# A change to a kernel

A Trainium2 kernel in raw Bass. Each change is traced through the code before it is run; then its result is given, and at the end why.

## The inputs

From the reference program:

~~~python
D_MODEL = 2048
BATCH = 1
SEQ = 256
DEPTH = 2
N_MIXERS = 2
GRID_W = 64
NORM_EPS = 1e-6
MLSTM_HEADS = 4
MLSTM_V_DIM = D_MODEL // MLSTM_HEADS
MLSTM_QK_DIM = MLSTM_V_DIM // 2
MLSTM_CHUNK = 128
MLSTM_F_BIAS_LO = 3.0
MLSTM_F_BIAS_HI = 6.0
MLSTM_IN = 2 * MLSTM_HEADS * MLSTM_QK_DIM + 2 * MLSTM_HEADS * MLSTM_V_DIM + 4 * MLSTM_HEADS
ATTN_HEAD_DIM = 128
ATTN_Q_HEADS = D_MODEL // ATTN_HEAD_DIM
ATTN_KV_HEADS = 4
ATTN_GROUPS = ATTN_Q_HEADS // ATTN_KV_HEADS
ATTN_Q_BLOCK = 128
ROPE_THETA = 10000.0
ATTN_IN = (ATTN_Q_HEADS + 2 * ATTN_KV_HEADS) * ATTN_HEAD_DIM
PEER_HEADS = 8
PEER_N_KEYS = 128
PEER_EXPERTS = PEER_N_KEYS ** 2
PEER_TOPK = 16
PEER_QUERY_DIM = 256
PEER_HALF = PEER_QUERY_DIM // 2
PEER_TOKEN_BLOCK = 128
PEER_V_SCALE = PEER_HEADS ** -0.5
kernel_name = "hybrid_mlstm_axialgqa_peer_encoder"
_drawn_inputs = setup_inputs
def setup_inputs(seed: int = 0) -> dict:
    key = jax.random.key(seed)
    ks = jax.random.split(key, 17)
    n_a = (DEPTH + N_MIXERS - 1) // N_MIXERS
    n_b = DEPTH // N_MIXERS
    f32 = jnp.float32
    nrm = lambda k, shape, scale: jax.random.normal(k, shape, f32) * scale
    gain = lambda k, shape: 1.0 + 0.05 * jax.random.normal(k, shape, f32)
    nq = ATTN_Q_HEADS * ATTN_HEAD_DIM
    f_bias = jnp.linspace(MLSTM_F_BIAS_LO, MLSTM_F_BIAS_HI, MLSTM_HEADS, dtype=f32)
    base = jnp.array([0.0, 1.0, 0.0, 1.0], f32)[:, None] * f_bias[None, :]
    return {
        'x': nrm(ks[0], (BATCH, SEQ, D_MODEL), 1.0),
        'ln_mix': gain(ks[1], (DEPTH, D_MODEL)),
        'ln_ffn': gain(ks[2], (DEPTH, D_MODEL)),
        'mlstm_w_in': nrm(ks[3], (n_a, D_MODEL, MLSTM_IN), D_MODEL ** -0.5),
        'mlstm_gate_bias': base[None] + nrm(ks[4], (n_a, 4, MLSTM_HEADS), 0.1),
        'mlstm_head_norm': gain(ks[5], (n_a, MLSTM_HEADS, MLSTM_V_DIM)),
        'mlstm_w_out': nrm(ks[6], (n_a, MLSTM_HEADS * MLSTM_V_DIM, D_MODEL), (MLSTM_HEADS * MLSTM_V_DIM) ** -0.5),
        'attn_w_in': nrm(ks[7], (n_b, D_MODEL, ATTN_IN), D_MODEL ** -0.5),
        'attn_q_norm': gain(ks[8], (n_b, ATTN_HEAD_DIM)),
        'attn_k_norm': gain(ks[9], (n_b, ATTN_HEAD_DIM)),
        'attn_w_out': nrm(ks[10], (n_b, nq, D_MODEL), nq ** -0.5),
        'peer_wq': nrm(ks[11], (DEPTH, D_MODEL, PEER_HEADS * PEER_QUERY_DIM), D_MODEL ** -0.5),
        'peer_k1': nrm(ks[12], (DEPTH, PEER_N_KEYS, PEER_HALF), PEER_HALF ** -0.5),
        'peer_k2': nrm(ks[13], (DEPTH, PEER_N_KEYS, PEER_HALF), PEER_HALF ** -0.5),
        'peer_u': nrm(ks[14], (DEPTH, PEER_EXPERTS, D_MODEL), D_MODEL ** -0.5),
        'peer_v': nrm(ks[15], (DEPTH, PEER_EXPERTS, D_MODEL), PEER_V_SCALE),
    }
def setup_inputs(seed=0):
    import zlib
    import numpy as np
    out = dict(_drawn_inputs(seed))
    spreads = {}
    factors = {'attn_q_norm': 4.857, 'attn_k_norm': 4.643}
    for name, (base, spread) in spreads.items():
        noise = np.random.default_rng([zlib.crc32(name.encode()), seed]).standard_normal(out[name].shape)
        drawn = base * np.exp(spread * noise) if base else spread * noise
        out[name] = __import__('jax').numpy.asarray(drawn.astype(out[name].dtype))
    for name, factor in factors.items():
        out[name] = (out[name] * factor).astype(out[name].dtype)
    return out
~~~

## The kernel

This version passes the check below. Parts that the changes do not touch are left out, as marked.

~~~python
import concourse.bass as bass
from concourse import mybir
# ... lines 3 to 8 stand in the diff
AX = mybir.AxisListType
P = 128
GRID_W = 64
EPS = 1e-6
# ... lines 13 to 16 left out
C_ID, C_IOTA, C_POW = 0, 128, 144
# ... lines 18 to 23 left out
C_TRI, C_ONES, C_MASK, C_SEL = (C_KEPT + m for m in (M_TRI, M_ONES, M_MASK, M_SEL))
C_ALL = C_KEPT + M_ALL
def constants():
# ... lines 27 to 33 left out
    for d in range(2):
        for b in range(2):
            t = (b * P + r)[:, None]
            seen = (s[None, :] <= t) if d == 0 else (s[None, :] >= t)
            at = C_MASK + (2 * d + b) * 256
# ... lines 39 to 54 left out
        self.eng, self.sem, self.n, self.loop = eng, sem, 0, 0
    def did(self, ins):
        self.n += 1
        ins.then_inc(self.sem, 1)
        return self.loop + self.n
    def need(self, count):
        self.eng.wait_ge(self.sem, count)
def trunk_kernel(nc, consts, x, ln_mix, ln_ffn, m_w_in, m_gate_bias, m_head_norm, m_w_out,
                 a_w_in, a_q_norm, a_k_norm, a_w_out, wq, k1T, k2T, u_tab, v_tab, out):
    D = x.shape[-1]
    KT = D // P
    NB = x.shape[1] // P
    T = NB * P
    M_HEADS, M_V = m_head_norm.shape[1:]
    M_QK = M_V // 2
    NQK, NV = M_HEADS * M_QK, M_HEADS * M_V
    DH = a_q_norm.shape[-1]
    A_HEADS = a_w_out.shape[1] // DH
    A_KV = (a_w_in.shape[2] // DH - A_HEADS) // 2
    HEADS = wq.shape[2] // (2 * P)
    TOPK = 16
    CH = 512
    QK = KT // 4
    SLOT = QK * CH
    NU, NVS = 4, 8
    UNITS = NB * HEADS
    assert SLOT == D and NB == 2 and T == 256 and M_V == CH and DH == P
# ... lines 82 to 94 stand in the diff
        bias = sb("bias", 16)
        small = sb("small", 40)
        keysT = sb("keysT", 2 * P)
        qkgain = sb("qkgain", 2 * P)
        ident = const[:, C_ID:C_ID + P]
        tri = [shared[:, M_TRI + d * P:M_TRI + (d + 1) * P] for d in range(2)]
        ones = shared[:, M_ONES:M_ONES + P]
        iota = const[:, C_IOTA:C_IOTA + 16]
# ... lines 103 to 108 stand in the diff
        u_rows, v_rows = (t.rearrange("l e d -> (l e) d") for t in (u_tab, v_tab))
        banks = [ctx.enter_context(nc.psum_tensor(f"bank{i}", [P, CH], F32)) for i in range(8)]
        acc, trb, mis = banks[0:4], banks[4:6], banks[6:8]
        consts_in, shared_in, gain_in = sem("consts_in"), sem("shared_in"), sem("gain_in")
        x_in = [sem("x_in0"), sem("x_in1")]
        keys_in, wg_in, qkg_in = sem("keys_in"), sem("wg_in"), sem("qkg_in")
        dve_done, act_done = sem("dve_done"), sem("act_done")
# ... lines 116 to 122 stand in the diff
        gates_full, exp_in, exp_out, ls_ready, cum_full = (sem(n) for n in ("gates_full", "exp_in", "exp_out", "ls_ready", "cum_full"))
        a_ready, bc_full, bc_used = sem("a_ready"), sem("bc_full"), sem("bc_used")
        negm_ready, en_ready, decay_ready = sem("negm_ready"), sem("en_ready"), sem("decay_ready")
# ... lines 126 to 132 stand in the diff
        u_landed = [sem(f"u_landed{s}") for s in range(NU)]
        v_landed = [sem(f"v_landed{s}") for s in range(NVS)]
        u_used = sem("u_used")
        v_used = sem("v_used")
        tanh_in, tanh_out, w_ready, diag_ready = sem("tanh_in"), sem("tanh_out"), sem("w_ready"), sem("diag_ready")
        x_out, stored = sem("x_out"), sem("stored")
        mproj = arena[:, :].rearrange("p (b n) -> p b n", b=NB)
        m_v = mproj[:, :, 2 * NQK:2 * NQK + NV]
# ... lines 141 to 147 stand in the diff
        aT = sb("aT", T, rows=8)
        m_M, m_negM, m_nm, m_en, m_den, m_dn, m_rr = (sb(f"m_stat{i}", 16) for i in range(7))
# ... lines 150 to 154 left out
        a_t1 = arena[:, 8192:9216].rearrange("p (b h d) -> p b h d", b=NB, d=DH)
# ... lines 156 to 162 stand in the diff
        scores_bh = scores.rearrange("p (b r) -> p b r", b=NB)
        wq_slot = [arena[:, (4 + i) * D:(5 + i) * D].rearrange("p (k n) -> p k n", n=2 * P) for i in range(2)]
        taken = [0]
        def tile(cols, dt=F32):
# ... lines 167 to 180 left out
        GR = {}
# ... lines 182 to 191 left out
        def wait_groups(eng, first, n):
            for par in range(2):
                last = max((g for g in range(first, first + n) if g % 2 == par), default=None)
                if last is not None:
                    eng.wait_ge(tr_out[par], last // 2 + 1)
        def copy_group(eng, copy, g, dst, cols=512, rows=P):
            eng.wait_ge(tr_full[g % 2], g // 2 + 1)
            src = trb[g % 2][0:rows, 0:cols]
# ... lines 200 to 208 stand in the diff
        LAST_GROUPS = GROUPS[:-1] + [(k, k + 1) for k in range(TOPK - 4, TOPK)]
        EXTRA = len(LAST_GROUPS) - len(GROUPS)
        W_CH = {"m_in": (0, 12), "m_out": (12, 4), "a_in": (16, 6), "a_out": (22, 4)}
        M_CHUNKS = 16
        ALL_CHUNKS = 26
# ... lines 214 to 219 left out
        def _(sp):
            sp.dma_start(xb[0], x[0, 0:P, :]).then_inc(x_in[0], 16)
            sp.dma_start(const[:, :], consts[:, 0:C_KEPT]).then_inc(consts_in, 16)
            sp.dma_start(xb[1], x[0, P:2 * P, :]).then_inc(x_in[1], 16)
# ... lines 224 to 244 stand in the diff
                    if l:
                        sp.wait_ge(sc_out, HEADS + 1)
                    sp.dma_start(keysT[:, i * P:(i + 1) * P], keys[i][l]).then_inc(keys_in, 16)
# ... lines 248 to 258 left out
            sp.wait_ge(h_ready, 8)
            load_queries(0)
# ... lines 261 to 267 stand in the diff
            for b in range(NB):
                sp.wait_ge(x_out, 4 * (NB + b + 1))
                sp.dma_start(out[0, b * P:(b + 1) * P, :], xb[b]).then_inc(stored, 16)
            sp.wait_ge(stored, 16 * NB)
        @block.gpsimd
        def _(pool):
# ... lines 274 to 278 left out
            def norm(s):
                for b in range(NB):
# ... lines 281 to 287 stand in the diff
                    for par in range(2):
                        gu = pair * 2 + (l * UNITS + par)
# ... lines 290 to 293 left out
                        for k in range(TOPK):
# ... lines 295 to 299 left out
                            ).then_inc(u_landed[k % NU], 16)
                            pool.wait_ge(v_used, gu * TOPK + (k + 1))
                            settle(pool)
                            nc.gpsimd.indirect_dma_start(
# ... lines 304 to 319 stand in the diff
        def _(act):
            st = Steps(act, act_done)
            copy = nc.scalar.copy
            act.sem_inc(acc_out, 4)
# ... lines 324 to 334 left out
            def copy_groups(name, b, dst):
# ... lines 336 to 349 stand in the diff
            for b in range(NB):
# ... lines 351 to 374 stand in the diff
            for i in range(8):
                act.wait_ge(h_full, i + 1)
                b, head = i // 4, i % 4
                nc.scalar.copy(m_h[:, b, head * M_V:(head + 1) * M_V], acc[i % 4][:, :]).then_inc(h_out, 1)
# ... lines 379 to 386 stand in the diff
                    lo, hi = blocks.start, blocks.stop
                    act.wait_ge(rq_full, n + 1)
                    nc.scalar.copy(q_nat[:, lo * 2 * P:hi * 2 * P], mis[0][:, lo * 2 * P:hi * 2 * P]).then_inc(rq_out, 1)
# ... lines 390 to 436 left out
                unit(base + UNITS - 1, False, LAST_GROUPS)
                results(1)
# ... lines 439 to 461 stand in the diff
            for g in range(2):
                if (GR["akT"] + g) % 2 == 0:
                    copy_group(act, copy, GR["akT"] + g, a_kT[:, 2 * g:2 * g + 2, :])
# ... lines 465 to 470 stand in the diff
                    if h >= 2:
                        act.wait_ge(tr_full[(GR["apt"] + h - 2) % 2], (GR["apt"] + h - 2) // 2 + 1)
                    for b in range(NB):
                        nc.scalar.activation(a_P[h % 2][:, b, :], mis[h % 2][:, b * T:(b + 1) * T], ACT.Exp,
                                             bias=a_nmx[:, 2 * (h % 2) + b:2 * (h % 2) + b + 1],
                                             accum_out=a_sum[:, 2 * (h % 2) + b:2 * (h % 2) + b + 1]).then_inc(ap_ready, 1)
                if 1 <= h <= A_HEADS and (GR["apt"] + h - 1) % 2 == 0:
                    if h >= 3:
                        act.wait_ge(o_full, h - 2)
# ... lines 480 to 491 stand in the diff
                pe.wait_ge(xn_ready, 2 * s + b + 1)
                transposes(name, xn[b], b)
            def transposes(name, src, b, ready=None):
                for q in range(4):
                    g = GR[name] + 4 * b + q
                    if ready is not None:
                        pe.wait_ge(ready, 4 * b + q + 1)
                    wait_bank(pe, g)
                    for i in range(4):
                        f = 4 * q + i
# ... lines 502 to 538 stand in the diff
                    pe.wait_ge(wq_landed[i], h * 16 + (l * HEADS * 16 + 16))
                for b in blocks:
                    for k in range(KT):
                        last = mm(mis[0][:, b * 2 * P:(b + 1) * 2 * P], actT[:, k, b * P:(b + 1) * P],
                                  wq_slot[k // 8][:, k % 8, :], start=(k == 0), stop=(k == KT - 1),
                                  skip_group_check=True)
# ... lines 545 to 559 left out
            def next_first(l):
                pe.wait_ge(keys_in, 32 * (l + 1))
                norm(2 * l + 1, f"n{2 * l + 1}", 0)
                router(l, 0, (0,))
            for b in range(NB):
                norm(0, "n0", b)
# ... lines 566 to 575 stand in the diff
                for d in range(2):
                    o = mis[1][:, b * 8 + d * 4:b * 8 + d * 4 + 4]
# ... lines 578 to 583 left out
            for g in range(8):
                wait_bank(pe, GR["qk"] + g)
                for i in range(4):
# ... lines 587 to 593 stand in the diff
                last = tp(trb[GR["a"] % 2][0:8, b * P:(b + 1) * P], ga[:, b * 8:(b + 1) * 8], ident)
            last.then_inc(tr_full[GR["a"] % 2], 1)
            wait_groups(pe, GR["a"], 1)
            for i in range(8):
                if i >= 2:
# ... lines 599 to 605 stand in the diff
                if i >= 2:
# ... lines 607 to 609 left out
                for d in range(M_QK // P):
# ... lines 611 to 623 stand in the diff
            for i in range(8):
# ... lines 625 to 631 left out
                last.then_inc(h_full, 1)
# ... lines 633 to 639 stand in the diff
                        mm(acc[n][:, :], ident, xb[b][:, n * CH:(n + 1) * CH], start=True, stop=False,
                           skip_group_check=True)
# ... lines 642 to 662 left out
                unit(base + UNITS - 1, True)
# ... lines 664 to 670 stand in the diff
                for i in range(4):
# ... lines 672 to 692 left out
            for h in range(A_HEADS + 1):
# ... lines 694 to 703 left out
                if h >= 1:
# ... lines 705 to 709 left out
                    for s in range(NB):
                        last = mm(acc[o % 4][:, 0:T], aproj[:, s, (A_HEADS + A_KV + kv) * P:(A_HEADS + A_KV + kv + 1) * P],
# ... lines 712 to 718 stand in the diff
            v = nc.vector
            st = Steps(dve, dve_done)
            did, need = st.did, st.need
            copy = v.tensor_copy
            dve.sem_inc(u_used, NU)
            dve.sem_inc(w_ready, 4)
            def norm(s, b, gain_no):
                dve.wait_ge(ssq_ready, 2 * s + b + 1)
                v.tensor_scalar(ms[:, b:b + 1], ssq[:, b:b + 1], 1.0 / D, EPS, ALU.mult, ALU.add).then_inc(ms_ready, 1)
                dve.wait_ge(rstd_ready, 2 * s + b + 1)
                dve.wait_ge(gain_in, 16 * (gain_no + 1))
                v.scalar_tensor_tensor(out=xn[b], in0=xb[b], scalar=rstd[:, b:b + 1], in1=gain[:, :],
                                       op0=ALU.mult, op1=ALU.mult).then_inc(xn_ready, 1)
            def copy_groups(name, groups, dst):
                for g in groups:
                    if (GR[name] + g) % 2:
                        copy_group(dve, copy, GR[name] + g, dst(g))
# ... lines 736 to 796 left out
            def add_output(first, l):
                stage, gain_no = 2 * l + 1, 2 * l + 2
                for c in range(4):
                    for b in range(NB):
# ... lines 801 to 807 stand in the diff
                            norm(stage, b, gain_no)
                            copy_groups(f"n{stage}", range(4 * b, 4 * b + 4), norm_dst)
                        if c == 3 and b == 0:
                            topk(l, l * UNITS, 0, l * (HEADS + 1) + 1)
# ... lines 812 to 818 stand in the diff
                                    mis[0][:, 0:32].rearrange("p (b g) -> p b g", b=NB),
# ... lines 820 to 822 left out
            g_i, g_f = g4[:, :, 0, :], g4[:, :, 1, :]
# ... lines 824 to 829 stand in the diff
            need(did(v.tensor_tensor(gz[:, 0:16], ge[:, 0:16], gr[:, 0:16], ALU.mult)))
# ... lines 831 to 847 left out
            for i in range(8):
# ... lines 849 to 855 stand in the diff
            need(st.n)
# ... lines 857 to 859 left out
            for i in range(8):
                head, b = i // 2, i % 2
                dve.wait_ge(s_full, i + 1)
# ... lines 863 to 869 stand in the diff
            need(did(v.scalar_tensor_tensor(out=m_dn[:, :], in0=m_den[:, :], scalar=-1.0, in1=m_den[:, :],
                                            op0=ALU.mult, op1=ALU.max)))
# ... lines 872 to 882 stand in the diff
            dve.wait_ge(gain_in, 32)
            dve.wait_ge(acc_out, 4 + 24)
# ... lines 885 to 894 stand in the diff
                for head in range(M_HEADS):
                    at = m_h[:, b, head * M_V:(head + 1) * M_V]
                    i = 4 * b + head
# ... lines 898 to 904 stand in the diff
# ... lines 905 to 946 left out
                with dve.Fori(0, HEADS - 1) as h:
                    at = st.n
# ... lines 949 to 954 left out
                with dve.Fori(0, HEADS - 1) as h:
                    at = st.n
# ... lines 957 to 960 left out
# ... lines 961 to 969 stand in the diff
            for c in range(5):
                par = c % 2
# ... lines 972 to 1004 left out
            def maxima(h):
                c = slice(2 * (h % 2), 2 * (h % 2) + 2)
                dve.wait_ge(as_full, h + 1)
# ... lines 1008 to 1013 stand in the diff
                    maxima(h + 1)
                if h < A_HEADS:
# ... lines 1016 to 1018 left out
                    for b in range(NB):
                        v.tensor_scalar(a_P[h % 2][:, b, :], a_P[h % 2][:, b, :],
                                        a_rs[:, 2 * (h % 2) + b:2 * (h % 2) + b + 1], None, ALU.mult).then_inc(an_ready, 1)
                if h >= 1 and (GR["apt"] + h - 1) % 2:
# ... lines 1023 to 1028 stand in the diff
        "attn_q_norm", "attn_k_norm", "attn_w_out", "peer_wq", "peer_k1", "peer_k2", "peer_u", "peer_v"]
# ... lines 1030 to 1051 left out
~~~

## The check

Each version is built for the chip and then run in the instruction-level simulator with its race detector on. The run must end, and the outputs must be finite and agree with the reference within bounds. A version can fail by a data race, a semaphore race, a deadlock, NaN or inf, wrong values, a read of memory that it has not written, or a refusal by the build. The simulator fills memory that was never written with NaN and refuses most reads of bytes that still belong to an earlier tile. The race detector takes semaphore waits and drains, with what follows from them, as order. Queue order serves between TensorE's matmuls and transposes, except in the row-tile case below; on another engine it does not order a compute instruction's write after an earlier compute instruction's read, whatever the distance. It also counts as data races, when nothing orders them, two engines on one PSUM bank and 32-partition quadrant, reads included; two matmuls from different row tiles of one tiling mode into one bank and quadrant; and two Pool instructions in which different Q7 cores both read or both write the same 16 partitions, the cores being counted from each operand's start partition. A wait on an engine's compute instruction covers its earlier compute instructions. Most reads of SBUF or PSUM bytes last written under another tensor's name are refused, padding included.

## Change 1, to the kernel above

~~~diff
--- before.py
+++ after.py
@@ -3,6 +3,7 @@
 from contextlib import ExitStack
 import numpy as np
 F32 = mybir.dt.float32
+F32R = mybir.dt.float32r
 U32 = mybir.dt.uint32
 ALU = mybir.AluOpType
 ACT = mybir.ActivationFunctionType
@@ -82,13 +83,19 @@
     with ExitStack() as ctx:
         def sb(name, cols, dt=F32, rows=P):
             return ctx.enter_context(nc.sbuf_tensor(name, [rows, cols], dt))
+        placed = {}
+        def sb_placed(name, cols):
+            placed[name] = -(-nc.sbuf_base // 32) * 32
+            return sb(name, cols)
+        def parts_in(name, cols, host, at=0):
+            return nc.alloc_sbuf_tensor_at(name, [P, cols], F32R, offset=placed[host] + 4 * at)
         def sem(name):
             return ctx.enter_context(nc.semaphore(name))
         const = sb("const", C_KEPT)
         shared = sb("shared", 3072)
         x_sb = sb("x_sb", NB * D)
-        actT_sb = sb("actT_sb", KT * T)
-        ring_sb = sb("ring_sb", (NU + NVS) * SLOT)
+        actT_sb = sb_placed("actT_sb", KT * T)
+        ring_sb = sb_placed("ring_sb", (NU + NVS) * SLOT)
         arena = sb("arena", 3 * NB * D)
         gain = sb("gain", D)
         w_gate = sb("w_gate", KT * 16)
@@ -103,6 +110,12 @@
         xb = [x_sb[:, b * D:(b + 1) * D] for b in range(NB)]
         actT = actT_sb[:, :].rearrange("p (k t) -> p k t", t=T)
         ring = [ring_sb[:, s * SLOT:(s + 1) * SLOT] for s in range(NU + NVS)]
+        w_parts = parts_in("w_parts", 8 * SLOT, "ring_sb")
+        w_lo_of = [w_parts[:, j * SLOT:(j + 1) * SLOT] for j in range(4)]
+        w_hi_of = [w_parts[:, (4 + j) * SLOT:(5 + j) * SLOT] for j in range(4)]
+        actT_hi = parts_in("actT_hi", KT * T, "actT_sb")[:, :].rearrange("p (k t) -> p k t", t=T)
+        actT_lo = parts_in("actT_lo", KT * T, "ring_sb", 10 * SLOT)[:, :].rearrange("p (k t) -> p k t", t=T)
+        lo_f32 = ring_sb[:, 10 * SLOT:12 * SLOT].rearrange("p (k t) -> p k t", t=T)
         xn = [arena[:, b * D:(b + 1) * D] for b in range(NB)]
         ssq, ms, rstd = small[:, 0:2], small[:, 8:10], small[:, 16:18]
         EXPERTS = u_tab.shape[1]
@@ -116,7 +129,10 @@
         ssq_ready, ms_ready, rstd_ready, xn_ready = sem("ssq_ready"), sem("ms_ready"), sem("rstd_ready"), sem("xn_ready")
         tr_full = [sem("tr_full_act"), sem("tr_full_dve")]
         tr_out = [sem("tr_out_act"), sem("tr_out_dve")]
-        w_landed = [sem(f"w_landed{s}") for s in range(8)]
+        tr_hi = sem("tr_hi")
+        w_landed = [sem(f"w_landed{j}") for j in range(4)]
+        w_hi = sem("w_hi")
+        w_lo = [sem(f"w_lo{j}") for j in range(4)]
         w_used = sem("w_used")
         first_full = sem("first_full")
         acc_out = sem("acc_out")
@@ -126,7 +142,7 @@
         s_full, s_used, p_ready = sem("s_full"), sem("s_used"), sem("p_ready")
         h_full, h_out, msh_ready, rh_ready, h_ready = (sem(n) for n in ("h_full", "h_out", "msh_ready", "rh_ready", "h_ready"))
         sq_ready, msq_ready, rq_ready, qk_ready = (sem(n) for n in ("sq_ready", "msq_ready", "rq_ready", "qk_ready"))
-        as_full, amax_ready, ap_ready, an_ready, o_full, o_out = (sem(n) for n in ("as_full", "amax_ready", "ap_ready", "an_ready", "o_full", "o_out"))
+        as_full, amax_ready, ap_ready, an_ready, o_full, o_hi, o_out = (sem(n) for n in ("as_full", "amax_ready", "ap_ready", "an_ready", "o_full", "o_hi", "o_out"))
         wq_landed = [sem("wq_landed0"), sem("wq_landed1")]
         rq_full, rq_out, rt_full, rt_out, sc_full, sc_out = (sem(n) for n in ("rq_full", "rq_out", "rt_full", "rt_out", "sc_full", "sc_out"))
         top_ready, gexp_ready, idx_ready, idx_taken = (sem(n) for n in ("top_ready", "gexp_ready", "idx_ready", "idx_taken"))
@@ -141,7 +157,8 @@
         m_o = mproj[:, :, 2 * NQK + NV:2 * NQK + 2 * NV]
         m_h = mproj[:, :, 0:NV]
         m_qkT = ring_sb[:, 8 * SLOT:10 * SLOT].rearrange("p (k t) -> p k t", t=T)
-        m_D = ring_sb[:, 10 * SLOT:12 * SLOT].rearrange("p (u t) -> p u t", t=T)
+        def m_D(u):
+            return mproj[:, u // 8, (u % 8) * T:(u % 8 + 1) * T]
         m_PT = actT_sb[:, 0:M_HEADS * 2 * T].rearrange("p (h s t) -> p h s t", h=M_HEADS, s=NB)
         g_sb, gf, ge, gd, gr, gz, gz2, gp = (sb(f"gate{i}", 32) for i in range(8))
         gls, ga, gB = sb("gls", 16), sb("ga", 16), sb("gB", 16)
@@ -156,7 +173,7 @@
         a_t2 = arena[:, 9216:10240].rearrange("p (b h d) -> p b h d", b=NB, d=DH)
         a_kT = ring[8][:, 0:A_KV * T].rearrange("p (k t) -> p k t", t=T)
         a_P = [ring[9][:, i * 512:(i + 1) * 512].rearrange("p (b s) -> p b s", b=NB) for i in range(2)]
-        a_PT = [ring[10][:, i * 512:(i + 1) * 512].rearrange("p (s t) -> p s t", s=NB) for i in range(2)]
+        a_PT = [ring[9][:, 1024 + i * 512:1024 + (i + 1) * 512].rearrange("p (s t) -> p s t", s=NB) for i in range(2)]
         a_mx, a_nmx, a_sum, a_rs = (sb(f"a_stat{i}", 4) for i in range(4))
         q_ssq, q_ms, q_r = sb("q_ssq", 8), sb("q_ms", 8), sb("q_r", 8)
         scores = arena[:, 2 * D:4 * D]
@@ -200,9 +217,29 @@
             if len(dst.shape) == 3:
                 src = src.rearrange("p (k t) -> p k t", t=dst.shape[2])
             copy(dst, src).then_inc(tr_out[g % 2], 1)
-        def norm_dst(g):
+        def norm_dst(g, of=None):
             b, q = g // 4, g % 4
-            return actT[:, 4 * q:4 * q + 4, b * P:(b + 1) * P]
+            return (actT if of is None else of)[:, 4 * q:4 * q + 4, b * P:(b + 1) * P]
+        SPLIT = {name: 8 * i for i, name in enumerate(("n0", "h", "n2"))}
+        def hi_groups(act, copy, name, b):
+            for g in range(4 * b, 4 * b + 4):
+                at = GR[name] + g
+                act.wait_ge(tr_full[at % 2], at // 2 + 1)
+                copy(norm_dst(g, actT_hi), trb[at % 2][:, :].rearrange("p (k t) -> p k t", t=P)).then_inc(tr_hi, 1)
+        def lo_groups(dve, name, b):
+            for g in range(4 * b, 4 * b + 4):
+                at = GR[name] + g
+                dve.wait_ge(tr_hi, SPLIT[name] + g + 1)
+                nc.vector.tensor_tensor(norm_dst(g, actT_lo), trb[at % 2][:, :].rearrange("p (k t) -> p k t", t=P),
+                                        norm_dst(g), ALU.subtract).then_inc(tr_out[at % 2], 1)
+        def hi_weights(act, c, quarters):
+            for j in quarters:
+                act.wait_ge(w_landed[j], c * 16 + 16)
+                nc.scalar.copy(w_hi_of[j], ring[j]).then_inc(w_hi, 1)
+        def lo_weights(eng, ops, c, quarters):
+            for j in quarters:
+                eng.wait_ge(w_hi, c * 4 + (j + 1))
+                ops.tensor_tensor(w_lo_of[j], ring[j], w_hi_of[j].bitcast(F32), ALU.subtract).then_inc(w_lo[j], 1)
         def qkT_dst(g):
             return m_qkT[:, 2 * g:2 * g + 2, :]
         GROUPS = [(k, k + 4) for k in range(0, TOPK, 4)]
@@ -224,21 +261,13 @@
             sp.dma_start(w_gate[:, :].rearrange("p (k n) -> p k n", n=16),
                          m_w_in[0, :, 2 * NQK + 2 * NV:].rearrange("(k p) n -> p k n", p=P)).then_inc(wg_in, 16)
             sp.dma_start(bias[:, :], m_gate_bias[0].rearrange("t h -> (t h)").partition_broadcast(P)).then_inc(wg_in, 16)
-            def load_chunks(w, first, n, after=None):
-                def load_pair(pair, after=None):
-                    for par in range(2):
-                        if par and after is not None:
-                            after()
-                        for j in range(4):
-                            c4 = pair * 8 + (4 * (first + par) + j + 1)
-                            sp.wait_ge(w_used, c4)
-                            src = w[j * CH:(j + 1) * CH, bass.ds(pair * (2 * CH) + par * CH, CH)]
-                            sp.dma_start(ring[4 * par + j].rearrange("p (k n) -> p k n", n=CH),
-                                         src.rearrange("(k p) n -> p k n", p=P)).then_inc(w_landed[4 * par + j], 16)
-                if after is not None:
-                    load_pair(0, after)
-                with sp.Fori(0 if after is None else 1, n // 2) as pair:
-                    load_pair(pair)
+            def load_chunks(w, first, n):
+                with sp.Fori(0, n) as c:
+                    for j in range(4):
+                        sp.wait_ge(w_used, c * 4 + (4 * first + j + 1))
+                        src = w[j * CH:(j + 1) * CH, bass.ds(c * CH, CH)]
+                        sp.dma_start(ring[j].rearrange("p (k n) -> p k n", n=CH),
+                                     src.rearrange("(k p) n -> p k n", p=P)).then_inc(w_landed[j], 16)
             def load_queries(l):
                 keys = [k1T, k2T]
                 for i in range(2):
@@ -261,7 +290,7 @@
             for i, g in enumerate((a_q_norm, a_k_norm)):
                 sp.dma_start(qkgain[:, i * P:(i + 1) * P], g[0].partition_broadcast(P)).then_inc(qkg_in, 16)
             sp.wait_ge(u_used, NU + UNITS * TOPK)
-            load_chunks(a_w_in[0], *W_CH["a_in"], after=lambda: sp.wait_ge(v_used, NVS + UNITS * TOPK))
+            load_chunks(a_w_in[0], *W_CH["a_in"])
             load_chunks(a_w_out[0], *W_CH["a_out"])
             sp.wait_ge(o_full, A_HEADS)
             load_queries(1)
@@ -281,7 +310,7 @@
                     pool.wait_ge(ms_ready, 2 * s + b + 1)
                     rsqrt_of(rstd[:, b:b + 1], ms[:, b:b + 1], 1).then_inc(rstd_ready, 1)
             def gathers(l):
-                pool.wait_ge(w_used, 8 + 4 * (M_CHUNKS if l == 0 else ALL_CHUNKS))
+                pool.wait_ge(w_used, 4 + 4 * (M_CHUNKS if l == 0 else ALL_CHUNKS))
                 if l:
                     pool.wait_ge(acc_out, 4 + 2 * ALL_CHUNKS)
                 with pool.Fori(0, UNITS // 2) as pair:
@@ -304,16 +333,26 @@
                                 out=v_slot[k % NVS], out_offset=None, in_=v_rows,
                                 in_offset=bass.IndirectOffsetOnAxis(ap=idx_cur[par][:, k:k + 1], axis=0),
                             ).then_inc(v_landed[k % NVS], 16)
+            def lo_chunks(first, end):
+                with pool.Fori(first, end) as c:
+                    lo_weights(pool, nc.gpsimd, c, range(4))
             norm(0)
+            lo_chunks(1, 13)
             for b in range(NB):
                 pool.wait_ge(msh_ready, b + 1)
                 rsqrt_of(h_r[:, 4 * b:4 * b + 4], h_ms[:, 4 * b:4 * b + 4], 4).then_inc(rh_ready, 1)
+            lo_chunks(13, 16)
             norm(1)
             gathers(0)
             norm(2)
+            lo_weights(pool, nc.gpsimd, 17, range(3))
             for c in range(5):
                 pool.wait_ge(msq_ready, c + 1)
                 rsqrt_of(q_r[:, :], q_ms[:, :], 8).then_inc(rq_ready, 1)
+                lo_weights(pool, nc.gpsimd, 17 + c, [3])
+                lo_weights(pool, nc.gpsimd, 18 + c, range(3))
+            lo_weights(pool, nc.gpsimd, 22, [3])
+            lo_chunks(23, 26)
             norm(3)
             gathers(1)
         @block.scalar
@@ -336,14 +375,19 @@
                 for g in range(4 * b, 4 * b + 4):
                     if (GR[name] + g) % 2 == 0:
                         copy_group(act, copy, GR[name] + g, dst(g))
-            def project(dst, first, pair0, pair1, func=ACT.Copy):
-                with act.Fori(pair0, pair1) as pair:
+            def split_ahead(c, quarters=3):
+                hi_weights(act, c, [3])
+                hi_weights(act, c + 1, range(quarters))
+            def project(dst, c0, c1, func=ACT.Copy):
+                with act.Fori(c0 // 2, c1 // 2) as pair:
                     for par in range(2):
+                        c = pair * 2 + par
+                        split_ahead(c)
                         for b in range(NB):
                             if b == 0:
-                                act.wait_ge(first_full, pair * 2 + (first + par + 1))
+                                act.wait_ge(first_full, c + 1)
                             else:
-                                act.wait_ge(w_used, pair * 8 + (8 + 4 * (first + par) + 4))
+                                act.wait_ge(w_used, c * 4 + 8)
                             nc.scalar.activation(dst[:, b, bass.ds(pair * (2 * CH) + par * CH, CH)],
                                                  acc[2 * par + b][:, :], func).then_inc(acc_out, 1)
             load_gain(0)
@@ -351,24 +395,25 @@
                 square(0, b)
             act.dma_start(shared[:, 0:M_ALL], consts[:, C_KEPT:C_ALL]).then_inc(shared_in, 16)
             for b in range(NB):
-                copy_groups("n0", b, norm_dst)
+                hi_groups(act, copy, "n0", b)
+            hi_weights(act, 0, range(3))
             act.wait_ge(xn_ready, 2)
             load_gain(1)
             act.wait_ge(exp_in, 1)
             nc.scalar.activation(ge[:, 0:16], gf[:, 0:16], ACT.Exp, scale=-1.0).then_inc(exp_out, 1)
-            project(mproj, 0, 0, 2)
+            project(mproj, 0, 4)
             for g in range(8):
                 if (GR["qk"] + g) % 2 == 0:
                     copy_group(act, copy, GR["qk"] + g, qkT_dst(g))
-            project(mproj, 0, 2, 3)
+            project(mproj, 4, 6)
             copy_group(act, copy, GR["a"], aT[:, :], cols=T, rows=8)
-            project(mproj, 0, 3, 4)
+            project(mproj, 6, 8)
             act.wait_ge(negm_ready, 1)
             nc.scalar.activation(m_en[:, :], m_nm[:, :], ACT.Exp).then_inc(en_ready, 1)
             for i in range(16):
-                nc.scalar.activation(m_D[:, i, :], m_D[:, i, :], ACT.Exp,
+                nc.scalar.activation(m_D(i), m_D(i), ACT.Exp,
                                      bias=m_negM[:, i:i + 1]).then_inc(decay_ready, 1)
-            project(mproj, 0, 4, 6, ACT.Sigmoid)
+            project(mproj, 8, 12, ACT.Sigmoid)
             for h in range(M_HEADS):
                 if (GR["pt"] + h) % 2 == 0:
                     copy_group(act, copy, GR["pt"] + h, m_PT[:, h, :, :])
@@ -379,8 +424,14 @@
                 if i:
                     st.need(st.n)
                 st.did(nc.scalar.activation(h_junk, acc[i % 4][:, :], ACT.Square, accum_out=h_ssq[:, i:i + 1]))
-            for b in range(NB):
-                copy_groups("h", b, norm_dst)
+                if i == 3:
+                    hi_weights(act, 12, [3])
+            for b in range(NB):
+                hi_groups(act, copy, "h", b)
+            hi_weights(act, 13, range(3))
+            with act.Fori(13, 15) as c:
+                split_ahead(c)
+            hi_weights(act, 15, [3])
             def peer(l):
                 def router(h, blocks=slice(0, NB)):
                     n = h + (l * (HEADS + 1) + 1) if blocks != slice(0, 1) else l * (HEADS + 1)
@@ -439,23 +490,29 @@
             act.wait_ge(h_ready, 8)
             load_gain(2)
             peer(0)
-            copy_groups("n2", 0, norm_dst)
+            hi_groups(act, copy, "n2", 0)
+            hi_weights(act, 16, [0])
             square(2, 1)
-            copy_groups("n2", 1, norm_dst)
+            hi_weights(act, 16, [1, 2, 3])
+            hi_groups(act, copy, "n2", 1)
             act.wait_ge(xn_ready, 6)
             load_gain(4)
             for c in range(5):
                 par = c % 2
+                if c:
+                    hi_weights(act, 16 + c, [3])
+                hi_weights(act, 17 + c, range(3))
                 if c:
                     act.wait_ge(msq_ready, c)
                 for b in range(NB):
                     if b == 0:
                         act.wait_ge(first_full, W_CH["a_in"][0] + c + 1)
                     else:
-                        act.wait_ge(w_used, 8 + 4 * (W_CH["a_in"][0] + c) + 4)
+                        act.wait_ge(w_used, 4 + 4 * (W_CH["a_in"][0] + c) + 4)
                     nc.scalar.activation(a_sq[:, b * CH:(b + 1) * CH], acc[2 * par + b][:, :],
                                          ACT.Square).then_inc(sq_ready, 1)
-            act.wait_ge(w_used, 8 + 4 * (W_CH["a_in"][0] + 5) + 4)
+            split_ahead(21)
+            act.wait_ge(w_used, 4 + 4 * (W_CH["a_in"][0] + 5) + 4)
             act.wait_ge(acc_out, 4 + 2 * (M_CHUNKS + 5))
             for b in range(NB):
                 nc.scalar.copy(aproj[:, b, 5 * CH:6 * CH], acc[2 + b][:, :]).then_inc(acc_out, 1)
@@ -465,6 +522,7 @@
             for g in range(8):
                 if (GR["aqT"] + g) % 2 == 0:
                     copy_group(act, copy, GR["aqT"] + g, actT[:, 2 * g:2 * g + 2, :])
+            hi_weights(act, 22, [3])
             for h in range(A_HEADS + 2):
                 if h < A_HEADS:
                     act.wait_ge(amax_ready, h + 1)
@@ -480,12 +538,16 @@
                     copy_group(act, copy, GR["apt"] + h - 1, a_PT[(h - 1) % 2])
                 if h >= 2:
                     act.wait_ge(o_full, h - 1)
-                    nc.scalar.copy(actT[:, h - 2, :], acc[(h - 2) % 4][:, 0:T]).then_inc(o_out, 1)
+                    nc.scalar.copy(actT_hi[:, h - 2, :], acc[(h - 2) % 4][:, 0:T]).then_inc(o_hi, 1)
+            hi_weights(act, 23, range(3))
+            with act.Fori(23, 25) as c:
+                split_ahead(c)
+            hi_weights(act, 25, [3])
             peer(1)
         @block.tensor
         def _(pe):
             mm, tp = nc.tensor.matmul, nc.tensor.transpose
-            pe.sem_inc(w_used, 8)
+            pe.sem_inc(w_used, 4)
             pe.sem_inc(v_used, NVS)
             pe.wait_ge(consts_in, 16)
             def norm(s, name, b):
@@ -502,37 +564,46 @@
                         last = tp(trb[g % 2][:, i * P:(i + 1) * P], src[:, f * P:(f + 1) * P], ident)
                     last.then_inc(tr_full[g % 2], 1)
                 wait_groups(pe, GR[name] + 4 * b, 4)
-            def project(first, pair0, pair1, second=None, within=None):
-                def products(pair, second=None, within=None):
-                    for par in range(2):
+            def project(first, end, second=None, within=None):
+                def quarter(c, par, b, j):
+                    if j == 0:
+                        pe.wait_ge(acc_out, c * 2 + (b + 1))
+                    if b == 0:
+                        pe.wait_ge(w_lo[j], c + 1)
+                    for k in range(QK):
+                        x_hi, x_lo = (t[:, QK * j + k, b * P:(b + 1) * P] for t in (actT_hi, actT_lo))
+                        w_hi_k, w_lo_k = (t[j][:, k * CH:(k + 1) * CH] for t in (w_hi_of, w_lo_of))
+                        for i, (xp, wp) in enumerate(((x_hi, w_hi_k), (x_hi, w_lo_k), (x_lo, w_hi_k))):
+                            last = mm(acc[2 * par + b][:, :], xp, wp, start=(j == 0 and k == 0 and i == 0),
+                                      stop=(j == 3 and k == QK - 1 and i == 2), skip_group_check=True)
+                    if b == 1:
+                        last.then_inc(w_used, 1)
+                    elif j == 3:
+                        last.then_inc(first_full, 1)
+                def by_quarters(c, par):
+                    for j in range(4):
                         for b in range(NB):
-                            if par == 0 and b == 1 and second is not None:
-                                second()
-                            pe.wait_ge(acc_out, pair * 4 + (2 * (first + par) + b + 1))
-                            for j in range(4):
-                                if par == 1 and b == 1 and j == 2 and within is not None:
-                                    within()
-                                if b == 0:
-                                    pe.wait_ge(w_landed[4 * par + j], pair * 16 + (16 * (first // 2) + 16))
-                                for k in range(QK):
-                                    last = mm(acc[2 * par + b][:, :], actT[:, QK * j + k, b * P:(b + 1) * P],
-                                              ring[4 * par + j][:, k * CH:(k + 1) * CH],
-                                              start=(j == 0 and k == 0), stop=(j == 3 and k == QK - 1),
-                                              skip_group_check=True)
-                                if b == 1:
-                                    last.then_inc(w_used, 1)
-                            if b == 0:
-                                last.then_inc(first_full, 1)
+                            quarter(c, par, b, j)
+                def by_blocks(c, second=None, within=None):
+                    for b in range(NB):
+                        if b == 1 and second is not None:
+                            second()
+                        for j in range(4):
+                            if b == 1 and j == 2 and within is not None:
+                                within()
+                            quarter(c, c % 2, b, j)
                 if second is not None:
-                    products(pair0, second)
-                    pair0 = pair0 + 1
+                    by_blocks(first, second)
+                    by_quarters(first + 1, 1)
+                    first += 2
+                stop = end - 2 if within is not None else end
+                if first < stop:
+                    with pe.Fori(first // 2, stop // 2) as pair:
+                        for par in range(2):
+                            by_quarters(pair * 2 + par, par)
                 if within is not None:
-                    pair1 = pair1 - 1
-                if pair0 < pair1:
-                    with pe.Fori(pair0, pair1) as pair:
-                        products(pair)
-                if within is not None:
-                    products(pair1, None, within)
+                    by_quarters(end - 2, 0)
+                    by_blocks(end - 1, None, within)
             def router(l, h, blocks=(0, 1)):
                 n = h + (l * (HEADS + 1) + 1) if blocks != (0,) else l * (HEADS + 1)
                 for i in range(2):
@@ -566,10 +637,12 @@
             pe.wait_ge(wg_in, 32)
             for b in range(NB):
                 for k in range(KT):
-                    last = mm(mis[0][:, b * 16:(b + 1) * 16], actT[:, k, b * P:(b + 1) * P],
-                              w_gate[:, k * 16:(k + 1) * 16], start=(k == 0), stop=(k == KT - 1))
+                    for part in (actT, lo_f32):
+                        last = mm(mis[0][:, b * 16:(b + 1) * 16], part[:, k, b * P:(b + 1) * P],
+                                  w_gate[:, k * 16:(k + 1) * 16], start=(k == 0 and part is actT),
+                                  stop=(k == KT - 1 and part is lo_f32))
             last.then_inc(gates_full, 1)
-            project(0, 0, 2)
+            project(0, 4)
             pe.wait_ge(shared_in, 16)
             pe.wait_ge(ls_ready, 1)
             for b in range(NB):
@@ -587,7 +660,7 @@
                     tile, b = 2 * g + i // 2, i % 2
                     last = tp(trb[(GR["qk"] + g) % 2][:, i * P:(i + 1) * P], mproj[:, b, tile * P:(tile + 1) * P], ident)
                 last.then_inc(tr_full[(GR["qk"] + g) % 2], 1)
-            project(0, 2, 3)
+            project(4, 6)
             pe.wait_ge(a_ready, 1)
             wait_bank(pe, GR["a"])
             for b in range(NB):
@@ -599,7 +672,7 @@
                     pe.wait_ge(bc_used, 2 * (i - 1))
                 mm(mis[i % 2][:, 0:T], shared[0:8, M_SEL + i * P:M_SEL + (i + 1) * P], aT[:, :],
                    start=True, stop=True).then_inc(bc_full, 1)
-            project(0, 3, 4)
+            project(6, 8)
             wait_groups(pe, GR["qk"], 8)
             for i in range(8):
                 head, b = i // 2, i % 2
@@ -611,13 +684,13 @@
                     last = mm(mis[i % 2][:, 0:T], m_qkT[:, 2 * head + d, b * P:(b + 1) * P],
                               m_qkT[:, NQK // P + 2 * head + d, :], start=(d == 0), stop=(d == M_QK // P - 1))
                 last.then_inc(s_full, 1)
-            project(0, 4, 6)
+            project(8, 12)
             for h in range(M_HEADS):
                 wait_bank(pe, GR["pt"] + h)
                 pe.wait_ge(p_ready, 2 * h + 2)
                 for i in range(4):
                     s, b = i // 2, i % 2
-                    last = tp(trb[(GR["pt"] + h) % 2][:, i * P:(i + 1) * P], m_D[:, 2 * h + b, s * P:(s + 1) * P], ident)
+                    last = tp(trb[(GR["pt"] + h) % 2][:, i * P:(i + 1) * P], m_D(2 * h + b)[:, s * P:(s + 1) * P], ident)
                 last.then_inc(tr_full[(GR["pt"] + h) % 2], 1)
             pe.wait_ge(acc_out, 4 + 24)
             wait_groups(pe, GR["pt"], M_HEADS)
@@ -633,7 +706,7 @@
             transposes("h", m_h[:, 0], 0, h_ready)
             pe.wait_ge(h_out, 8)
             pe.wait_ge(act_done, 8)
-            project(12, 0, 2, second=lambda: transposes("h", m_h[:, 1], 1, h_ready), within=lambda: next_first(0))
+            project(12, 16, second=lambda: transposes("h", m_h[:, 1], 1, h_ready), within=lambda: next_first(0))
             def peer(l):
                 def seed(b):
                     for n in range(4):
@@ -664,7 +737,7 @@
             peer(0)
             norm(2, "n2", 0)
             pe.wait_ge(x_out, 4 * NB)
-            project(16, 0, 3, second=lambda: norm(2, "n2", 1))
+            project(16, 22, second=lambda: norm(2, "n2", 1))
             pe.wait_ge(qk_ready, 10)
             for g in range(2):
                 wait_bank(pe, GR["akT"] + g)
@@ -712,7 +785,7 @@
                                   a_PT[o % 2][:, s, :], start=(s == 0), stop=(s == NB - 1))
                     last.then_inc(o_full, 1)
             pe.wait_ge(o_out, A_HEADS)
-            project(22, 0, 2, within=lambda: next_first(1))
+            project(22, 26, within=lambda: next_first(1))
             peer(1)
         @block.vector
         def _(dve):
@@ -801,7 +874,7 @@
                         if b == 0:
                             dve.wait_ge(first_full, first + c + 1)
                         else:
-                            dve.wait_ge(w_used, 8 + 4 * (first + c) + 4)
+                            dve.wait_ge(w_used, 4 + 4 * (first + c) + 4)
                         at = xb[b][:, c * CH:(c + 1) * CH]
                         v.tensor_tensor(at, acc[2 * (c % 2) + b][:, :], at, ALU.add).then_inc(acc_out, 1)
                         if c == 3:
@@ -812,7 +885,9 @@
             dve.wait_ge(consts_in, 16)
             for b in range(NB):
                 norm(0, b, 0)
-            copy_groups("n0", range(8), norm_dst)
+            for b in range(NB):
+                lo_groups(dve, "n0", b)
+            lo_weights(dve, v, 0, range(3))
             dve.wait_ge(gates_full, 1)
             dve.wait_ge(wg_in, 32)
             n = did(v.tensor_tensor(g_sb[:, :].rearrange("p (b g) -> p b g", b=NB),
@@ -824,6 +899,7 @@
             def w4(t):
                 return t[:, 0:16].rearrange("p (x h) -> p x h", h=4)
             v.scalar_tensor_tensor(out=w4(gf), in0=g_f, scalar=-1.0, in1=g_f, op0=ALU.mult, op1=ALU.max).then_inc(exp_in, 1)
+            lo_weights(dve, v, 0, [3])
             dve.wait_ge(exp_out, 1)
             need(did(v.tensor_scalar(gd[:, 0:16], ge[:, 0:16], 2.0, None, ALU.add)))
             need(did(v.reciprocal(gr[:, 0:16], gd[:, 0:16])))
@@ -849,7 +925,7 @@
                 dve.wait_ge(bc_full, i + 1)
                 for b in range(NB):
                     mask = shared[:, M_MASK + (2 * (i // 4) + b) * 256:M_MASK + (2 * (i // 4) + b + 1) * 256]
-                    v.tensor_tensor_reduce(m_D[:, 2 * i + b, :], mis[i % 2][:, 0:T], mask, 1.0, 0.0, ALU.add,
+                    v.tensor_tensor_reduce(m_D(2 * i + b), mis[i % 2][:, 0:T], mask, 1.0, 0.0, ALU.add,
                                            ALU.max, m_M[:, 2 * i + b:2 * i + b + 1]).then_inc(bc_used, 1)
             dve.wait_ge(bc_used, 16)
             did(v.tensor_scalar(m_negM[:, :], m_M[:, :], -1.0, None, ALU.mult))
@@ -863,7 +939,7 @@
                 for d in range(2):
                     k = (d * M_HEADS + head) * 2 + b
                     dve.wait_ge(decay_ready, k + 1)
-                    v.tensor_tensor_reduce(m_D[:, k, :], mis[i % 2][:, 0:T], m_D[:, k, :], M_QK ** -0.5, 0.0,
+                    v.tensor_tensor_reduce(m_D(k), mis[i % 2][:, 0:T], m_D(k), M_QK ** -0.5, 0.0,
                                            ALU.mult, ALU.add, m_den[:, k:k + 1]).then_inc(s_used, 1)
             dve.wait_ge(s_used, 16)
             dve.wait_ge(en_ready, 1)
@@ -872,11 +948,11 @@
             need(did(v.tensor_tensor(m_dn[:, :], m_dn[:, :], m_en[:, :], ALU.max)))
             need(did(v.reciprocal(m_rr[:, :], m_dn[:, :])))
             for i in range(8):
-                did(v.tensor_scalar(m_D[:, i, :], m_D[:, i, :], m_rr[:, i:i + 1], None, ALU.mult))
+                did(v.tensor_scalar(m_D(i), m_D(i), m_rr[:, i:i + 1], None, ALU.mult))
             for i in range(8):
                 need(st.n - 7 + i)
-                v.scalar_tensor_tensor(out=m_D[:, i, :], in0=m_D[:, 8 + i, :], scalar=m_rr[:, 8 + i:9 + i],
-                                       in1=m_D[:, i, :], op0=ALU.mult, op1=ALU.add).then_inc(p_ready, 1)
+                v.scalar_tensor_tensor(out=m_D(i), in0=m_D(8 + i), scalar=m_rr[:, 8 + i:9 + i],
+                                       in1=m_D(i), op0=ALU.mult, op1=ALU.add).then_inc(p_ready, 1)
             for h in range(M_HEADS):
                 if (GR["pt"] + h) % 2:
                     copy_group(dve, copy, GR["pt"] + h, m_PT[:, h, :, :])
@@ -885,10 +961,12 @@
             for b in range(NB):
                 did(v.tensor_tensor(m_o[:, b, :], m_o[:, b, :], gain[:, :], ALU.mult))
             gated = st.n
-            for b in range(NB):
+            def head_ms(b):
                 dve.wait_ge(act_done, 4 * b + 4)
                 c = slice(4 * b, 4 * b + 4)
                 v.tensor_scalar(h_ms[:, c], h_ssq[:, c], 1.0 / M_V, EPS, ALU.mult, ALU.add).then_inc(msh_ready, 1)
+            head_ms(0)
+            for b in range(NB):
                 dve.wait_ge(h_out, 4 * b + 4)
                 dve.wait_ge(rh_ready, b + 1)
                 need(gated)
@@ -898,7 +976,9 @@
                     v.scalar_tensor_tensor(out=at, in0=at, scalar=h_r[:, i:i + 1],
                                            in1=m_o[:, b, head * M_V:(head + 1) * M_V],
                                            op0=ALU.mult, op1=ALU.mult).then_inc(h_ready, 1)
-                copy_groups("h", range(4 * b, 4 * b + 4), norm_dst)
+                if b == 0:
+                    head_ms(1)
+                lo_groups(dve, "h", b)
             add_output(12, 0)
             def peer(l):
                 def unit(b, gu, nxt, groups=GROUPS):
@@ -961,9 +1041,12 @@
                 st.n = at + UNIT_STEPS * (HEADS - 1)
                 unit(1, base + UNITS - 1, None, LAST_GROUPS)
             peer(0)
-            for b in range(NB):
-                norm(2, b, 3)
-                copy_groups("n2", range(4 * b, 4 * b + 4), norm_dst)
+            norm(2, 0, 3)
+            lo_groups(dve, "n2", 0)
+            lo_weights(dve, v, 16, [0])
+            norm(2, 1, 3)
+            lo_weights(dve, v, 16, [1, 2, 3])
+            lo_groups(dve, "n2", 1)
             dve.wait_ge(qkg_in, 32)
             need(did(v.tensor_scalar(qkgain[:, 0:P], qkgain[:, 0:P], DH ** -0.5, None, ALU.mult)))
             HC = CH // DH
@@ -1008,6 +1091,9 @@
                 need(did(v.tensor_reduce(a_mx[:, c], mis[h % 2][:, :].rearrange("p (b s) -> p b s", b=NB),
                                          AX.X, ALU.max)))
                 v.tensor_scalar(a_nmx[:, c], a_mx[:, c], -1.0, None, ALU.mult).then_inc(amax_ready, 1)
+            def output_lo(h):
+                dve.wait_ge(o_hi, h + 1)
+                v.tensor_tensor(actT_lo[:, h, :], acc[h % 4][:, 0:T], actT[:, h, :], ALU.subtract).then_inc(o_out, 1)
             maxima(0)
             for h in range(A_HEADS + 1):
                 if h + 1 < A_HEADS:
@@ -1023,6 +1109,9 @@
                     if h >= 3:
                         dve.wait_ge(o_full, h - 2)
                     copy_group(dve, copy, GR["apt"] + h - 1, a_PT[(h - 1) % 2])
+                if h >= 2:
+                    output_lo(h - 2)
+            output_lo(A_HEADS - 1)
             add_output(22, 1)
             peer(1)
 _INS = ["x", "ln_mix", "ln_ffn", "mlstm_w_in", "mlstm_gate_bias", "mlstm_head_norm", "mlstm_w_out", "attn_w_in",
~~~

### Trace

1. The hunks, in order.
   - F32R is added.
   - `sb_placed` and `parts_in` add second tensors at the offsets of `actT_sb` and `ring_sb`.
   - New names: `w_parts` (ring slots 0 to 7), `actT_hi` (over `actT_sb`), `actT_lo` (over slots 10 and 11). `lo_f32` is a view of `ring_sb` over slots 10 and 11.
   - Semaphores: `tr_hi`, `w_hi`, `w_lo[4]` and `o_hi` are new; `w_landed` shrinks from 8 to 4.
   - `m_D` moves to `mproj` columns 0 to 2047, and `a_PT` to `ring[9]`.
   - Helpers `hi_groups`, `lo_groups`, `hi_weights` and `lo_weights` are added.
   - SP loads slots 0 to 3 only. The initial credit on `w_used` falls from 8 to 4.
   - Pool, ACT and DVE gain splitting steps. PE does three F32R products per k tile, plus a two-part gate product.
   - The `m_D` uses, `head_ms`, the n2 order and `output_lo` change on DVE.

2. Weight slots. SP writes `ring[j]` for chunk c after `w_used >= 4c+j+1`; with credit 4, chunk 0 passes j=0 to 3 at values 1 to 4. Chunk 1, j=0 needs 5, which is PE's completion of chunk 0, quarter 0, b=1. Is the high part (slot 4+j) overwritten while PE reads it? ACT waits `w_landed[j] >= 16c+16`, which follows that `w_used` increment, so both slots of the quarter are free. This closes for the middle and last chunks by the same count, except chunk 16, which follows the gathers into these slots and rests on the `u_used` and `v_used` waits as well.

3. The low part is written in place: `w_lo_of[j]` is slot j, the bytes of `ring[j]`. Inputs are `ring[j]`, last written by DMA under `ring_sb`, and `w_hi_of[j].bitcast(F32)`, last written by ACT under `w_parts`. PE reads both through `w_parts`, after `w_lo[j] >= c+1`. The low step waited on `w_hi >= 4c+j+1`, so both parts are covered. The names agree: each read uses the name of its last writer.

4. Does the start deadlock? ACT does hi 0 to 2 of chunk 0, then waits `exp_in`. DVE does lo 0 to 2, the gates and `exp_in`, then `lo_weights(dve, v, 0, [3])`, which needs `w_hi` 4. ACT reaches `split_ahead(0)` after the Exp and gives 4. PE's gate matmuls precede `project`, so `gates_full` arrives. No cycle. Pool's chunk 12 needs `w_hi` 52; ACT gives it at `if i == 3: hi_weights(act, 12, [3])`, after `act_done` increments that do not depend on Pool. Pool then serves `msh_ready`. This closes.

5. `m_D(u)` at `mproj[:, u // 8, (u % 8) * T:...]`, T=256, covers columns 0 to 2047, the q and k area (`2 * NQK` = 2048). Are q and k still being read when DVE writes it? The "qk" transposes precede the broadcast matmuls on PE, and DVE waits `bc_full >= i+1`, which covers them. `m_h` writes the same columns later; ACT waits `h_full`, after the "pt" transposes in PE order, and DVE's own accesses precede `p_ready`. Everything stays in the arena tensor. Closed.

6. Transpose banks. `hi_groups` reads `trb[at % 2]` on ACT and increments `tr_hi`; `lo_groups` waits `SPLIT[name]+g+1` and reads the same bank on DVE, then increments `tr_out`. PE's next write to the bank waits for `tr_out`. For n0, g=0 needs `tr_hi` 1, and g=7 needs 8; "h" starts at 9, "n2" at 17. ACT and DVE never overlap on one bank, and 24 increments match the three stages.

7. Who writes the bytes that `lo_groups` reads? The operands are the PSUM bank and `norm_dst(g)`. With `of=None`, `norm_dst` returns `actT`, a view of `actT_sb`. ACT wrote the bytes with `copy(norm_dst(g, actT_hi), ...)`, and `actT_hi` is its own tensor from `nc.alloc_sbuf_tensor_at("actT_hi", ...)` at the offset of `actT_sb`. For n0, g=0 that is k tiles 0 to 3, columns 0 to 127: last writer `actT_hi`, reader `actT_sb`. Could an earlier write under `actT_sb` count? At n0 nothing has written `actT_sb`; the old `copy_groups("n0", ..., norm_dst)` is the removed line. The check refuses most reads of bytes last written under another tensor's name. The wait on `tr_hi` orders the two but does not change the name.

8. The same pattern recurs. The gate product reads `for part in (actT, lo_f32)`: `actT` bytes come from `actT_hi`, and `lo_f32` (a `ring_sb` view) bytes from `actT_lo`. `output_lo` reads `actT[:, h, :]` after ACT wrote `actT_hi[:, h - 2, :]`. Only the weight path uses `.bitcast(F32)` on the writer's own tensor.

9. Legality before that read. PE takes F32R for both operands, and all of those operands are produced as F32R outputs by ACT, DVE or Pool. Pool reads and writes SBUF only in `lo_weights`, as the Trainium skill's PSUM page requires, since GpSimd has no PSUM access. DVE's `tensor_tensor` in `lo_groups` has one PSUM input and one SBUF input, so the rule of at most one PSUM tensor input holds. Whether the builder objects to overlapping placement is not shown.

10. Attention tail. `acc[o % 4]` is now read by ACT, then by DVE after `o_hi`; `o_out` comes from DVE. `a_PT` fills `ring[9]` columns 1024 to 2047, beside `a_P` in 0 to 1023. `actT_hi` head h-2 is written after `o_full >= h-1`, so that head's query has been read. These close.

11. Weighing. Slot credits, bank order and the moved `m_D` hold in the printed lines. The first questionable access, certain on every schedule, is DVE's first `lo_groups` subtraction for n0, which reads through `actT_sb` bytes last written under `actT_hi`. The forecast is a refused read there; what remains open is whether the placed alias is treated as the same tensor.

Verdict before the run: it reads memory that it has not written, or goes out of bounds (chance of passing: 23 in 100).

### Result

The version read memory that it had not written, or went out of bounds.

~~~text
RuntimeError: Attempt to read data for sbuf tensor actT_sb (id: 9) accessed memory that's potentially conflicting with
  - actT_hi_50 (line 91, 
~~~

## Trying a fix

Steps 7 and 8 already found this fault. The message names `actT_sb` as the tensor read and `actT_hi_50` as the conflicting one, placed at line 91, where the text is cut. A repair has to read the high and low parts under their writers' names; all three places need it.

~~~diff
--- before.py
+++ after.py
@@ -114,7 +114,8 @@
         w_lo_of = [w_parts[:, j * SLOT:(j + 1) * SLOT] for j in range(4)]
         w_hi_of = [w_parts[:, (4 + j) * SLOT:(5 + j) * SLOT] for j in range(4)]
-        actT_hi = parts_in("actT_hi", KT * T, "actT_sb")[:, :].rearrange("p (k t) -> p k t", t=T)
-        actT_lo = parts_in("actT_lo", KT * T, "ring_sb", 10 * SLOT)[:, :].rearrange("p (k t) -> p k t", t=T)
-        lo_f32 = ring_sb[:, 10 * SLOT:12 * SLOT].rearrange("p (k t) -> p k t", t=T)
+        x_hi_parts = parts_in("actT_hi", KT * T, "actT_sb")[:, :]
+        x_lo_parts = parts_in("actT_lo", KT * T, "ring_sb", 10 * SLOT)[:, :]
+        actT_hi, actT_lo, hi_f32, lo_f32 = (t.rearrange("p (k t) -> p k t", t=T) for t in (
+            x_hi_parts, x_lo_parts, x_hi_parts.bitcast(F32), x_lo_parts.bitcast(F32)))
         xn = [arena[:, b * D:(b + 1) * D] for b in range(NB)]
         ssq, ms, rstd = small[:, 0:2], small[:, 8:10], small[:, 16:18]
@@ -232,5 +233,5 @@
                 dve.wait_ge(tr_hi, SPLIT[name] + g + 1)
                 nc.vector.tensor_tensor(norm_dst(g, actT_lo), trb[at % 2][:, :].rearrange("p (k t) -> p k t", t=P),
-                                        norm_dst(g), ALU.subtract).then_inc(tr_out[at % 2], 1)
+                                        norm_dst(g, hi_f32), ALU.subtract).then_inc(tr_out[at % 2], 1)
         def hi_weights(act, c, quarters):
             for j in quarters:
@@ -638,7 +639,7 @@
             for b in range(NB):
                 for k in range(KT):
-                    for part in (actT, lo_f32):
+                    for part in (hi_f32, lo_f32):
                         last = mm(mis[0][:, b * 16:(b + 1) * 16], part[:, k, b * P:(b + 1) * P],
-                                  w_gate[:, k * 16:(k + 1) * 16], start=(k == 0 and part is actT),
+                                  w_gate[:, k * 16:(k + 1) * 16], start=(k == 0 and part is hi_f32),
                                   stop=(k == KT - 1 and part is lo_f32))
             last.then_inc(gates_full, 1)
@@ -1094,5 +1095,5 @@
             def output_lo(h):
                 dve.wait_ge(o_hi, h + 1)
-                v.tensor_tensor(actT_lo[:, h, :], acc[h % 4][:, 0:T], actT[:, h, :], ALU.subtract).then_inc(o_out, 1)
+                v.tensor_tensor(actT_lo[:, h, :], acc[h % 4][:, 0:T], hi_f32[:, h, :], ALU.subtract).then_inc(o_out, 1)
             maxima(0)
             for h in range(A_HEADS + 1):
~~~

The subtractions and the gate product now read F32 views of the tensors that were written, as the weight path does, and no byte, wait or count changes. The risk is that a bitcast view does not keep the writer's name, or that a later fault was hidden: the n0 read is early, so most of the split schedule has not yet been exercised. The printed waits close, which tips the weight towards a pass. Chance of passing: 72 in 100.

The patched version passed the check.

The pass confirms that reading through `x_hi_parts` and `x_lo_parts`, viewed as F32, satisfies the check; the patched version was not run on a chip. The patch only quiets the check: by the code the same instructions read the same bytes in the same order, and only the tensor name of each read differs. It gives up no overlap, wait or part of the split. The subtractions and the gate product were patched together, so the need for each hunk is not proven alone. The printed lines show no further place to mend.

## Why change 1 failed

The rule comes from the check's text: most reads of bytes last written under another tensor's name are refused; here the read was refused even though a semaphore orders the write before it. Before the change the copies from the transpose banks and their readers both went through `actT_sb`, so writer and reader shared one name.

A chip should not be harmed: the code has the semaphore order the write before the read of the same bytes, and names do not exist there. That is an inference from the code, not run.

On a chip. Only the checker objects to this; by the code and the pages no harm to the result on a chip follows (not run).

The trace in hindsight. The forecast was right, and steps 7 and 8 decided it. One clause of step 4 is false as written: the `act_done` increments follow `h_full`, and PE reaches those products only after `project(8, 12)`, which waits on `w_lo` from Pool's chunks 1 to 11. They do not depend on Pool's chunk 12 or on its `msh_ready` step, so the conclusion that there is no cycle stands. Recounted: `w_hi` 52 for chunk 12, `tr_hi` thresholds 1, 9 and 17, `m_D` columns 0 to 2047 and the `a_PT` range 1024 to 2047 all hold. The result settles the doubt left in step 11: the check does not take the placed alias as the same tensor. The doubt in step 9 about overlapping placement closes too, since the patched version keeps that overlap and passes. No step used a left-out line for the finding.

To carry over. When a change places a second tensor over an existing one to hold another dtype, check that each read goes through the name that last wrote those bytes, with a `bitcast` on that name where the dtype differs; a semaphore alone does not satisfy this check.
